# A change to a kernel

A Trainium2 kernel in Tile. Each change is traced through the code before it is run; then its result is given, and at the end why.

## The inputs

From the reference program:

~~~python
D_MODEL = 1024
BATCH = 1
SEQ = 256
DEPTH = 2
GRID_W = 64
CTX_LEN = 256
EPS = 1e-6
POOL_WINDOWS = (2, 4, 8, 16)
POOL_GROUPS = 4
POOL_GROUP_DIM = D_MODEL // 16
POOL_WIDTH = POOL_GROUPS * POOL_GROUP_DIM
SGU_CHUNK = 128
SGU_HEADS = 4
SGU_HEAD_DIM = D_MODEL // 16
SGU_WIDTH = SGU_HEADS * SGU_HEAD_DIM
NA_HEAD_DIM = 64
NA_HEADS = D_MODEL // 128
NA_WIDTH = NA_HEADS * NA_HEAD_DIM
NA_KH = 8
NA_KW = 16
ROPE_THETA = 10000.0
N_BRANCH = 3
D_FF = 4 * D_MODEL
P_END = POOL_WIDTH
U_END = P_END + SGU_WIDTH
VS_END = U_END + SGU_WIDTH
Q_END = VS_END + NA_WIDTH
K_END = Q_END + NA_WIDTH
V_END = K_END + NA_WIDTH
PROJ_COLS = V_END + N_BRANCH * D_MODEL
SPLIT_POINTS = (P_END, U_END, VS_END, Q_END, K_END, V_END)
N_MIXERS = 3
D_FF_2 = 4 * D_MODEL
NORM_EPS = 1e-6
ROPE_BASE = 10000.0
A_HEADS = 8
A_DQK = D_MODEL // (2 * A_HEADS)
A_DV = D_MODEL // A_HEADS
A_CHUNK = 128
A_IN = 2 * A_HEADS * A_DQK + A_HEADS * A_DV + D_MODEL + 4 * A_HEADS
SWA_HEADS = 16
def setup_inputs(seed=0):
    out = dict(first_inputs(seed))
    for name, value in second_inputs(seed + 1).items():
        if name != "x":
            out[name + "_2"] = value
    return out
def setup_inputs(seed=0):
    import zlib
    import numpy as np
    out = dict(_drawn_inputs(seed))
    spreads = {}
    factors = {'na_rpb': 7.042,
     'norm_mix_2': 6.592,
     'norm_ffn_2': 4.599,
     'mlstm_head_norm_2': 8.0,
     'swa_sink_2': 8.0,
     'final_norm_2': 2.797}
    for name, (base, spread) in spreads.items():
        noise = np.random.default_rng([zlib.crc32(name.encode()), seed]).standard_normal(out[name].shape)
        drawn = base * np.exp(spread * noise) if base else spread * noise
        out[name] = jnp.asarray(drawn.astype(out[name].dtype))
    for name, factor in factors.items():
        out[name] = (out[name] * factor).astype(out[name].dtype)
    return out
~~~

## The kernel

This version passes the check below. Parts that the changes do not touch are left out, as marked.

~~~python
from contextlib import contextmanager, nullcontext
from itertools import cycle
import numpy as np
import ml_dtypes
import concourse.bacc as bacc
import concourse.bass as bass
import concourse.tile as tile
from concourse import mybir
from concourse.bass_utils import run_bass_kernel_spmd
F32 = mybir.dt.float32
F32R = mybir.dt.float32r
BF16 = mybir.dt.bfloat16
# ... lines 13 to 15 left out
P = 128
D = 1024
KT = 8
T = 512
L = 256
# ... lines 21 to 24 left out
CTX, LAT = 0, 1
# ... lines 26 to 38 left out
        for _ in range(self.at.count(self.n)):
# ... lines 40 to 42 left out
        for _ in self.parts:
            pass
class Builder:
    def __init__(self, tc, io, stack):
        self.tc, self.nc, self.io = tc, tc.nc, io
# ... lines 48 to 50 left out
        self.ready, self.late = [], []
# ... lines 52 to 55 left out
        self.cp = pool("consts", bufs=1)
# ... lines 57 to 64 left out
    def t(self, tag, shape=(P, T), dt=F32):
        return self.xp.tile(list(shape), dt, tag=tag, bufs=self.SLOTS[tag], name=self.name(tag))
    def T1(self, shape=(P, L)):
        return self.t("T1", shape)
    def sm(self, n, s="sm"):
        return self.xp.tile([P, n], F32, tag="sm", bufs=24, name=self.name(s))
    def ps(self, tag, shape=(P, T), s=None):
        bufs = {"mm": 2, "mx": 1, "S": 2, "T": 2, "acc": 1}[tag]
        return self.pp.tile(list(shape), F32, tag=tag, bufs=bufs, name=self.name(s or tag))
# ... lines 74 to 78 left out
    def act(self, out, in_, func=AF.Copy, **kw):
        return self.nc.scalar.activation(out, in_, func, **kw)
    def stt(self, out, a, scalar, b, op0, op1):
        return self.nc.vector.scalar_tensor_tensor(out, a, scalar, b, op0, op1)
    def mm(self, out, lhsT, rhs, start=True, stop=True, **kw):
        return self.nc.tensor.matmul(out, lhsT=lhsT, rhs=rhs, start=start, stop=stop, **kw)
    def tr(self, out, in_):
        k = in_.shape[0]
        return self.nc.tensor.transpose(out, in_, self.ident[:k, :k])
# ... lines 88 to 115 left out
    def rows_of(self, pss, tiles, ks_of, xs, r0, r1, a, e, steps=None, strict=False):
# ... lines 117 to 137 left out
    def group(self, tiles, ks_of, xs, cols, evac, steps=None):
# ... lines 139 to 149 left out
    def gemm(self, aps, xs, c0, evac, head=0, tail=0, order=(LAT, CTX), pre=None, mid=None, flush=True):
        kt, n = len(xs), len(aps)
        by_stream = [(L, T)] if c0 else [(s * L, (s + 1) * L) for s in order]
        ks_of = lambda d: range(kt)
        i = 0
        while i < n - tail:
            m = max(head, 1) if i == 0 else 1
            cols = by_stream if m > 1 and not self.ready else [(c0, T)]
            tiles = [(i + j, self.ready.pop(0) if self.ready else self.wload(aps[i + j], kt))
                     for j in range(m)]
            steps = Steps(pre, PRE) if pre and i == 0 else None
            self.group(tiles, ks_of, xs, cols[:1], evac, steps)
            if steps:
                steps.finish()
            for ae in cols[1:]:
                for tile in tiles:
                    self.group([tile], ks_of, xs, [ae], evac)
            if m == 1:
                self.drip()
            i += m
        if flush:
            self.flush()
        if tail:
            tiles = [(i + j, self.wload(aps[i + j], kt)) for j in range(tail)]
            self.last_tiles(tiles, ks_of, xs, by_stream, evac, mid)
    def flush(self):
        late, self.late = self.late, []
        for part in late:
            part()
    def last_tiles(self, tiles, ks_of, xs, by_stream, evac, mid):
        steps = Steps(mid, MID) if mid else None
        for s, cols in enumerate(by_stream):
            for tile in tiles:
                self.group([tile], ks_of, xs, [cols], evac, steps if s else None)
        if steps:
            steps.finish()
    def gemm2(self, aps, xs, c0, evac, tail=0, mid=None):
        n = len(aps)
        for i in range(n - tail):
            w = self.wload(aps[i], 8)
            for j in range(2):
                self.group([(2 * i + j, w)], lambda d: range(4 * (d % 2), 4 * (d % 2) + 4),
                           xs, [(c0, T)], evac)
            self.drip()
        if tail:
            tiles = [(2 * i + j, w) for i, w in
                     [(i, self.wload(aps[i], 8)) for i in range(n - tail, n)] for j in range(2)]
            by_stream = [(L, T)] if c0 else [(L, T), (0, L)]
            self.last_tiles(tiles, lambda d: range(4 * (d % 2), 4 * (d % 2) + 4), xs,
                            by_stream, evac, mid)
    def gemm_rows(self, aps, n, xs, banks, evac, between=None, c0=0):
        pss = [self.ps(tag)[:, :n] for tag in banks]
        m = 8 // len(aps)
        for i, ap in enumerate(aps):
            wh, wl = self.ready.pop(0) if self.ready else self.wload(ap, m * n // P)
            for c, ps in enumerate(pss, c0 // P):
                for j in range(m):
                    k = i * m + j
                    xh, xl = (x[:, c * P:(c + 1) * P] for x in xs[k])
                    rh, rl = (x[:, j * n:(j + 1) * n] for x in (wh, wl))
                    self.mm(ps, xh, rh, start=(k == 0), stop=False)
                    self.mm(ps, xh, rl, start=False, stop=False)
                    self.mm(ps, xl, rh, start=False, stop=(k == KT - 1))
                if k == KT - 1:
                    with self.sooner(SOONER):
                        evac(c, ps)
            self.flush()
            if between and 2 * (i + 1) == len(aps):
                between()
            self.drip()
    def load(self, pool, name, shape=None, dt=F32, tag=None):
        src = self.io[name]
# ... lines 222 to 224 left out
    def consts(self):
        nc, cp = self.nc, self.cp
        cs = [self.load(cp, f"c{b}") for b in range(2)]
        self.silu = [cp.tile([P, KT, 2], F32, name=f"silu{b}") for b in range(2)]
        for c, t in zip(cs, self.silu):
            self.act(t, c, AF.Tanh, scale=0.5)
            self.stt(t, t, 1.0, c, ALU.add, ALU.mult)
            nc.vector.tensor_scalar_mul(t, t, 0.5)
        self.ct0 = cp.tile([P, KT, 32], F32, name="ct0")
        nc.vector.memset(self.ct0, 0.0)
        nc.vector.tensor_copy(self.ct0[:, :, 0:2], self.silu[0])
        self.h = cp.tile([P, KT, T], F32, name="h")
        self.sums = cp.tile([P, T], F32, name="sums")
        self.sq_last = {}
        self.ones = cp.tile([P, P], F32, name="ones")
        nc.vector.memset(self.ones, 1.0)
        self.mean = cp.tile([P, 1], F32, name="mean")
        nc.vector.memset(self.mean, 1.0 / D)
# ... lines 243 to 252 stand in the diff
        xs = self.new_xs("A")
        A = cp.tile([P, KT, 2], F32, name="A0_0")
        R = {}
        def squares():
            for s in (LAT, CTX):
                for k in range(KT):
                    self.square(k, s * L, (s + 1) * L, adder=nc.vector)
        def rstd(r, s):
            pr = self.rows(r)
            R[s] = self.T1()
            self.act(R[s], pr)
        def products(half):
            ps = sums[half] = self.ps("acc", (P, L))
            for k in range(KT):
                src = self.io["wfirst"][half, k]
                if half and k < 4:
                    raw = self.t("Y", (P, 2, 512))
                    nc.sync.dma_start(raw, src)
                    raw = [raw[:, i] for i in range(2)]
                else:
                    raw = [self.t("Q" if half else "B") for _ in range(2)]
                    for i in range(2):
                        nc.sync.dma_start(raw[i], src[:, i])
                for g in range(4):
                    ins = self.mm(ps[32 * g:32 * g + 32, :], self.ct0[:, k, :],
                                  raw[g // 2][:, g % 2 * L:g % 2 * L + L],
                                  start=(k == 0), stop=(k == KT - 1))
                if half == 0 and k == 4:
                    with self.tc.issue_after(ins.ins):
                        rs[CTX] = self.variance(CTX)
                        rstd(rs[LAT], LAT)
                if half == 0 and k == KT - 1:
                    with self.tc.issue_after(ins.ins):
                        rstd(rs[CTX], CTX)
                if half and k in (5, 7):
                    second.append(self.wload(ws[1, len(second)], 8, nc.gpsimd))
                yield ins
            if half:
                columns = self.mod_out(0, (0, 1), 4 * half, ps)
                yield
                yield columns()
        def modulated(ks):
            self.norm_scale(0, 0, A, ks)
            for k in ks:
                for s in (LAT, CTX):
                    self.modulate(xs, s, A, self.mod[0][:, 0], R[s], (k,))
# ... lines 299 to 301 left out
        for s, src in ((LAT, "xT"), (CTX, "ctxT")):
            nc.sync.dma_start(self.h[:, :, s * L:(s + 1) * L], self.io[src])
        self.ident = self.load(cp, "ident")
        self.vec = [self.load(cp, "vec0")]
        squares()
        rs[LAT] = self.variance(LAT)
        self.whole(products(0))
        columns = self.mod_out(0, (0, 1), 0, sums[0])
# ... lines 310 to 312 left out
        first.append(self.wload(ws[0, 1], 8))
        modulated(range(1, 4))
        pss = [self.ps(tag) for tag in ("mm", "mm", "mx", "S")]
# ... lines 316 to 321 left out
        def finish(evac):
            self.rows_of(pss, tiles(second), ks_of, xs, 4, KT, 0, T)
            self.take(pss, tiles(second), 0, T, evac)
            self.drip()
        self.vec += [self.load(cp, f"vec{i}") for i in range(1, 4)]
        self.fin = self.load(cp, "fin")
        return xs, finish
    def mod_out(self, i, cgs, f0, ps):
        n = len(cgs)
        rows = self.T1((P, n, P))
        self.act(rows.rearrange("p a b -> p (a b)"), ps)
        def columns():
            pt = self.ps("T", (P, n, P))
            for j, cg in enumerate(cgs):
                ins = self.tr(pt[:, j, :], rows[:, j, :])
                src = pt[:, j, :].rearrange("p (g c) -> p g c", g=4)[:, :, 0:2]
                bias = self.vec[i][:, 16 + cg * 8 + f0:16 + cg * 8 + f0 + 4]
                self.nc.vector.tensor_add(self.mod[i][:, cg, f0:f0 + 4], src,
                                          bias.unsqueeze(2).to_broadcast([P, 4, 2]))
            return ins
        return columns
    def mod_units(self, i, groups):
        w, sc = self.io[f"wmod{i}"], self.silu[i // 2]
        def unit(cg, half, k):
            raw = self.staged(w[cg, k][:, half * 512:half * 512 + 512], 512, cycle(["mraw"]))
            a0, a1 = self.macc[:, 0], self.macc[:, 1]
            alone = i % 2 == 1 and cg >= 2
            if not alone or k % 2 == 0:
                s = LAT if alone else CTX
                if k == 0:
                    self.nc.vector.tensor_scalar_mul(a0, raw, sc[:, k, s:s + 1])
                else:
                    self.stt(a0, raw, sc[:, k, s:s + 1], a0, ALU.mult, ALU.add)
            if not alone or k % 2:
                if k < 2 - (not alone):
                    self.act(a1, raw, scale=sc[:, k, LAT:LAT + 1])
                else:
                    self.act(raw, raw, scale=sc[:, k, LAT:LAT + 1])
# ... lines 360 to 375 stand in the diff
                out += [((i, cg), (lambda cg=cg, half=half, k=k: unit(cg, half, k)))
                        for k in range(KT)]
        return out
    def drip(self):
        self.owed += self.rate
        while self.owed >= 1 and self.pending:
            self.owed -= 1
            self.one()
        self.owed = min(self.owed, 1.0)
    def one(self):
        self.pending.pop(0)[1]()
    def need(self, i, cg):
        while any(key == (i, cg) for key, _ in self.pending):
            self.one()
        self.flush()
    def scales(self, i, which):
        self.need(i, 3 * which)
        self.need(i, 1 + 3 * which)
        a = self.cp.tile([P, KT, 2], F32, name=f"A{i}_{which}")
        self.norm_scale(i, which, a, range(KT))
        return a, self.mod[i][:, 3 * which]
    def norm_scale(self, i, which, a, ks):
        k0, k1 = ks[0], ks[-1] + 1
        g = self.vec[i][:, 8 * which + k0:8 * which + k1].unsqueeze(2)
        self.stt(a[:, k0:k1], self.mod[i][:, 1 + 3 * which, k0:k1], 1.0,
                 g.to_broadcast([P, k1 - k0, 2]), ALU.add, ALU.mult)
    def square(self, k, c0, c1, slot=None, adder=None, **kw):
        slot = c0 // L if slot is None else slot
        sums = self.sums[:, slot * L:(slot + 1) * L]
        sq = sums if k == 0 else self.T1()
# ... lines 406 to 412 left out
    def variance(self, s):
        ps = self.ps("T", (P, 2))
        self.mean_square(ps, s)
        v, r = self.sm(2), self.sm(2)
        self.nc.vector.tensor_scalar(v, ps, EPS, None, ALU.add)
        self.nc.gpsimd.tensor_tensor(r, v, self.m05[:, :2], ALU.pow)
        return r
    def mean_square(self, ps, slot):
        parts = [self.sums[:, slot * L:(slot + 1) * L], self.sq_last.pop(slot)]
        for j in range(2):
            for i, part in enumerate(parts):
                self.mm(ps[:, j:j + 1], part[:, j * P:(j + 1) * P], self.mean,
                        start=(i == 0), stop=(i == 1))
    def rows(self, r):
        n = r.shape[1]
        pr = self.ps("T", (P, n * P))
        for j in range(n):
            self.mm(pr[:, j * P:(j + 1) * P], r[:, j:j + 1].to_broadcast([P, P]), self.ident)
        return pr
    def norm_twice(self, xs, A, S):
        ps = self.ps("T", (P, 4))
        self.mean_square(ps[:, 0:2], LAT)
        self.mean_square(ps[:, 2:4], CTX)
        v, r = self.sm(4), self.sm(4)
        self.nc.vector.tensor_scalar(v[:, 0:2], ps[:, 0:2], EPS, None, ALU.add)
        self.stt(v[:, 2:4], v[:, 0:2], EPS, ps[:, 2:4], ALU.mult, ALU.add)
# ... lines 439 to 441 left out
        R = self.T1()
# ... lines 443 to 449 left out
    def plain_xs(self, A, S):
        xs = []
# ... lines 452 to 456 left out
        def scale(k):
# ... lines 458 to 462 left out
    def norm(self, xs, s, A, S, keep=None):
        v = self.variance(s)
        yield
        R = self.rows(v)
        if s == CTX or keep is not None:
            pr, R = R, self.T1()
            self.act(R, pr)
        if keep is not None:
            keep.append(R)
        self.modulate(xs, s, A, S, R, range(KT))
    def whole(self, parts):
        for _ in parts:
            pass
    def modulate(self, xs, s, A, S, R, ks):
        c0, c1 = s * L, (s + 1) * L
# ... lines 478 to 484 left out
    def new_xs(self, tag, n=KT):
        return [(self.t(tag, dt=F32R), self.t(tag, dt=F32R)) for _ in range(n)]
    def add_to_h(self, g, squares=True, gain=None, then=None):
        def evac(d, ps, c0, c1):
            for s in range(2):
                a, b = max(c0, s * L), min(c1, (s + 1) * L)
                if a < b:
                    hv = self.h[:, d, a:b]
                    self.stt(hv, ps[:, a - c0:b - c0], g[:, d, s:s + 1], hv, ALU.mult, ALU.add)
                    if squares:
                        self.square(d, a, b)
                        if gain is not None:
                            self.square(d, a, b, CTX, scale=gain[:, d:d + 1])
                    if then:
                        then(d)
        return evac
    def mlp(self, i, xs, c0, tag, pre=None, mid=None, before_last=None, gain=None, plain=None):
# ... lines 502 to 506 left out
        def up(q, **kw):
            hs = []
            def evac(j, ps, a, b, bias=0.0):
                n = b - a
                r = self.t("Q")[:, :n]
                self.act(r, ps, AF.Relu, bias=bias)
                sq = self.t("Q")[:, :n]
                self.nc.vector.tensor_mul(sq, r, r)
                if j == len(hs):
                    hs.extend(self.new_xs(tag, 1))
                hi, lo = hs[j]
                self.act(hi[:, a:b], r, AF.Square)
                self.nc.vector.tensor_sub(lo[:, a:b], sq, hi[:, a:b].bitcast(F32))
            aps = [w1[4 * q + j] for j in range(4)]
# ... lines 521 to 540 left out
        up(0, head=3, pre=pre)
# ... lines 542 to 549 left out
        down(7, tail=3, mid=mid)
    def rope(self, dst, src, perm, tab):
        ps = self.ps("T", (P, L))
        self.mm(ps, perm, src)
        t1, t2 = self.T1(), self.T1()
        self.nc.gpsimd.tensor_mul(t1, src, tab[:, 0, :])
        self.nc.vector.tensor_mul(t2, ps, tab[:, 1, :])
        self.nc.vector.tensor_add(dst, t1, t2)
    def to_tokens(self, src, dst, c0):
        n = (T - c0) // P
        pt = self.ps("T", (P, 4, P))
# ... lines 561 to 564 left out
    def put_k(self, kh, kl, c, src):
        for hh in range(2):
            r, o = HALF[hh], HALF[1 - hh]
            self.act(kh[hh][r, c], src[r])
            self.act(kh[hh][o, c], src[r])
            self.nc.vector.tensor_sub(kl[r, c], src[r], kh[hh][r, c].bitcast(F32))
    def put_q(self, q, c, src, scale=1.0):
        for hh in range(2):
            r, o = HALF[hh], HALF[1 - hh]
            self.act(q[r, hh, c], src[r], scale=scale)
            self.stt(q[o, hh, c], src[r], scale, q[r, hh, c].bitcast(F32), ALU.mult, ALU.subtract)
# ... lines 576 to 579 left out
    def attend_lat(self, S, bias, sink=None):
        nc = self.nc
        mx, den = self.sm(4), self.sm(3)
        nc.vector.reduce_max(mx[:, 0:1], S[:, :L], axis=AX.X)
        nc.vector.tensor_tensor_reduce(S[:, L:], S[:, L:], bias, 1.0, mx[:, 0:1],
                                       ALU.add, ALU.max, mx[:, 1:2])
        if sink is None:
            nc.vector.tensor_scalar_mul(mx[:, 2:3], mx[:, 1:2], -1.0)
        else:
            nc.vector.tensor_scalar(mx[:, 2:3], mx[:, 1:2], sink, -1.0, ALU.max, ALU.mult)
        e = self.t("E")
        self.act(e, S, AF.Exp, bias=mx[:, 2:3], accum_out=den[:, 0:1])
        if sink is not None:
            self.act(den[:, 1:2], sink, AF.Exp, bias=mx[:, 2:3])
# ... lines 594 to 596 left out
        pt = self.ps("T", (P, 4, P))
        for b in range(4):
            self.tr(pt[:, b, :], e[:, b * P:(b + 1) * P])
        pT = self.t("W", (P, 4, P))
        self.act(pT, pt)
        return pT
    def attend_ctx(self, q, kh, kl, hh):
        nc = self.nc
        S = self.ps("S", (P, 2, L))
        for qt in range(2):
            self.score(S[:, qt, :], q, slice(qt * P, (qt + 1) * P), kh, kl, hh)
        mx, den = self.sm(4), self.sm(4)
        nc.vector.reduce_max(mx[:, 0:2], S, axis=AX.X)
        nc.vector.tensor_scalar_mul(mx[:, 2:4], mx[:, 0:2], -1.0)
        e = self.t("E")
        for qt in range(2):
            self.act(e[:, qt * L:(qt + 1) * L], S[:, qt, :], AF.Exp, bias=mx[:, 2 + qt:3 + qt],
# ... lines 614 to 619 left out
        pt = self.ps("T", (P, 2, 2, P))
        for qt in range(2):
            for b in range(2):
                self.tr(pt[:, qt, b, :], pn[:, qt, b * P:(b + 1) * P])
        pT = self.t("W", (P, 4, P))
        self.act(pT, pt.rearrange("p a b c -> p (a b) c"))
        return [pT[:, 0:2, :], pT[:, 2:4, :]]
    def weigh(self, o, qt, pts, v, vcols):
        nb = pts[0].shape[1]
        for b in range(nb):
            for hh in range(2):
                self.mm(o[64 * hh:64 * hh + 64, qt, :], v[b][:, vcols[hh]:vcols[hh] + 64],
# ... lines 632 to 635 left out
def block1(b, ph, l, xs, pre, after):
    nc, io = b.nc, b.io
    c0 = 0 if l == 0 else L
    segs = 2 if l == 0 else 1
    swT = b.load(ph, f"swT{l}", tag="swT")
    sgb = b.load(ph, f"sgb{l}", tag="sgb")
    wpl = b.load(ph, f"wpl{l}", tag="wpl")
    if l == 0:
        b.rope1 = b.load(ph, "rope1")
        b.perm1 = b.load(ph, "perm1")
        b.icnt = b.load(ph, "icnt")
    pscale = b.vec[l][:, 64:66]
    b.rate = 0.0 if l else RATES[l][0]
    win = io[f"win{l}"]
    qs, kh, kl = [], [], []
    for _ in range(4):
# ... lines 652 to 673 stand in the diff
        for s in range(c0 // L, 2):
            nc.gpsimd.memset(pads[j][:, s, :PAD], 0.0)
            nc.gpsimd.memset(pads[j][:, s, PAD + L:], 0.0)
        b.act(pads[j][:, c0 // L:, PAD:PAD + L], ps.rearrange("p (s t) -> p s t", t=L))
    u = [b.t("B") for _ in range(2)]
    def evac_first(j, ps, a, e):
        if j < 2:
            b.act(u[j][:, a:e], ps)
        else:
            evac_p(j - 2, ps, a, e)
    vn = {}
    def evac_vs(c, ps):
# ... lines 686 to 688 left out
        nc.vector.tensor_scalar(r[:, 0:1], mv[:, 1:2], EPS, None, ALU.add)
        nc.gpsimd.tensor_tensor(r[:, 1:2], r[:, 0:1], b.m05[:, :1], ALU.pow)
        vn[c] = b.T1()
        nc.vector.tensor_scalar(vn[c], ps, mv[:, 0:1], r[:, 1:2], ALU.subtract, ALU.mult)
    aps = [win[j] for j in (2, 3, 0, 1)] + [io[f"wvs{l}"][j] for j in range(2)]
    if l == 0:
        pre(evac_first)
    else:
        b.gemm(aps[:3], xs, c0, evac_first, head=3)
        b.ready = [b.wload(ap, KT) for ap in aps[3:]]
        b.whole(pre)
        b.gemm(aps[3:4], xs, c0, lambda j, *r: evac_first(j + 3, *r))
    b.gemm_rows(aps[4:], L, xs, ("T", "T", "S", "S")[c0 // P:], evac_vs, c0=c0)
    br = b.new_xs("B", 4)
    b.gemm([win[10 + j] for j in range(2)], xs, 0, evac_k, flush=False)
    for j in range(2):
        pm = b.ps("S", (P, 4, P))
        for c in sorted(vn):
            for hh in range(2):
                hd = 2 * j + hh
                b.mm(pm[64 * hh:64 * hh + 64, c, :], vn[c][:, hd * 64:(hd + 1) * 64], swT[:, hd, :])
        t = b.t("B", (P, 4, P))
        f = c0 // P
        nc.vector.tensor_add(t[:, f:, :], pm[:, f:, :],
                             sgb[:, j, :].unsqueeze(1).to_broadcast([P, 4 - f, P]))
# ... lines 714 to 716 left out
    b.gemm([win[12 + j] for j in range(2)], xs, 0, lambda j, *r: evac_k(j + 2, *r), flush=False)
    pooled = []
    for j in range(2):
        s0 = c0 // L
        p = pads[j][:, s0:]
        lev = b.t("Y", (P, 2, 2, LP))
        x, y = lev[:, 0, s0:], lev[:, 1, s0:]
        eng = nc.gpsimd if j else nc.vector
        add = eng.tensor_add
        add(x[:, :, 1:272], p[:, :, 0:271], p[:, :, 1:272])
        add(y[:, :, 2:270], x[:, :, 1:269], x[:, :, 3:271])
        if j == 1:
            add(x[:, :, 4:268], y[:, :, 2:266], y[:, :, 6:270])
            add(y[:, :, 8:264], x[:, :, 4:260], x[:, :, 12:268])
        t = b.t("B", (P, 2, L))
        for half, sr in ((0, x), (1, y)):
            r0, r1 = 64 * half, 64 * half + 64
            ic = b.icnt[r0:r1, j, :].unsqueeze(1).to_broadcast([64, segs, L])
            eng.tensor_mul(t[r0:r1, s0:], sr[r0:r1, :, PAD:PAD + L], ic)
        eng.tensor_sub(t[:, s0:], t[:, s0:], p[:, :, PAD:PAD + L])
        pooled.append(t.rearrange("p s t -> p (s t)")[:, c0:])
    vt = [b.t("B") for _ in range(4)]
    b.rate = RATES[l][0]
    b.gemm_rows([io[f"wv{l}"][j] for j in range(4)], T, xs, ("S", "S", "mx", "mm"),
                lambda c, ps: b.act(vt[c], ps))
    for j in range(2):
        ps = b.ps("S")[:, c0:]
        b.mm(ps, wpl[:, j, :], pooled[j])
        hi, lo = br[j][0][:, c0:], br[j][1][:, c0:]
# ... lines 746 to 752 stand in the diff
        o = b.ps("acc", (P, 2, P), s="pv")
        for qt in range(2):
            pts, Ss = [], [b.ps("S") for _ in range(2)]
            for hh in range(2):
                b.score(Ss[hh], qs[j], slice(L + qt * P, L + (qt + 1) * P), kh[j], kl[j], hh)
            for hh in range(2):
                bias = b.T1()
# ... lines 760 to 765 stand in the diff
            o = b.ps("acc", (P, 2, P), s="pv")
            for qt in range(2):
                b.weigh(o, qt, [p[qt] for p in pts], vt, vcols)
            b.pair_out(o, a, 0)
        at.append(a)
    y = [t[:, i] for t in [b.t("Y", (P, 2, T)) for _ in range(4)] for i in range(2)]
    n = T - c0
    def gate(col, dst):
        b.gemm([win[col]], xs, c0, lambda j, ps, a, e: b.act(dst, ps, AF.Tanh, scale=0.5))
    for d2 in range(4):
        ds = (2 * d2, 2 * d2 + 1)
        gs = [b.t("G") for _ in range(2)]
# ... lines 778 to 780 left out
        w = b.wload(io[f"wps{l}"][d2], 8)
        for j, d in enumerate(ds):
# ... lines 783 to 785 left out
            b.stt(yd, yd, 1.0, ps, ALU.add, ALU.mult)
            ps = b.ps(next(b.banks))[:, :n]
            b.mm3(ps, w, range(4 * j + 2, 4 * j + 4), br[2:4], c0, T)
            b.stt(tg, tg, 1.0, ps, ALU.add, ALU.mult)
            nc.gpsimd.tensor_add(yd, yd, tg)
    ys = b.new_xs("B")
    for d2 in range(4):
        ds = (2 * d2, 2 * d2 + 1)
        ga = [b.t("G") for _ in range(2)]
        for j, d in enumerate(ds):
            gate(34 + d, ga[j][:, c0:])
# ... lines 797 to 803 stand in the diff
    g1 = b.cp.tile([P, KT, 2], F32, name=f"g1_{l}")
    nc.vector.tensor_scalar_mul(g1, b.mod[l][:, 2], 0.5)
    A, S = b.scales(l, 1)
# ... lines 807 to 818 stand in the diff
    i = 2
    mask = b.load(ph, "cmask", dt=BF16)
    pick = ph.tile([P, 64], F32R, name="pick")
    nc.vector.tensor_add(pick, b.ident[:, :64], b.ident[:, 64:])
    identb = ph.tile([P, P], BF16, name="identb")
    nc.vector.tensor_copy(identb, b.ident)
    win = io["mwin"]
    gb = b.vec[i][:, 64:65]
    b.rate = RATES[i][0]
    hn = b.cp.tile([P, 8], F32, name="hn")
    nc.vector.tensor_scalar_mul(hn, b.vec[i][:, 65:73], 0.5)
    gs = b.t("G")
    kT, qT, kt = ([b.t("Q") for _ in range(2)] for _ in range(3))
    v1 = [b.t("Q", (P, 4, 129)) for _ in range(4)]
    def evac_first(j, ps, a, e):
        if j == 0:
            b.act(gs[:, a:e], ps, AF.Identity, bias=gb)
            return
        b.act(kT[j - 1][:, a:e], ps, scale=0.125)
        if e == T:
            return lambda: b.to_tokens(kT[j - 1], lambda c: kt[j - 1][:, c * P:(c + 1) * P], 0)
    b.gemm([win[24], win[4], win[5]], xs, 0, evac_first, head=3,
           order=(CTX, LAT), pre=pre)
# ... lines 842 to 849 left out
    ax = b.t("E")
    b.stt(ax[64:], gs[64:], -1.0, gs[64:], ALU.mult, ALU.min)
    b.act(ax[64:], ax[64:], AF.Exp)
    b.act(ax[64:], ax[64:], AF.Ln, bias=b.ones[64:, 0:1])
    lf = row("E")
    b.stt(lf[0:32], gs[64:96], 0.0, ax[64:96], ALU.min, ALU.subtract)
    b.stt(fore(lf[32:64]), back(gs[96:128]), 0.0, back(ax[96:128]), ALU.min, ALU.subtract)
    bt, e = row("W"), row("W")
    for j in range(4):
        c = slice(j * P, (j + 1) * P)
        nc.vector.tensor_tensor_scan(bt[:, c], b.ones[:64], lf[:, c], 0.0, ALU.mult, ALU.add)
# ... lines 861 to 863 left out
    M = row("W")
    m0 = ph.tile([64, 5], F32, name="m0")
    nc.vector.memset(m0, 0.0)
    for j in range(4):
        c = slice(j * P, (j + 1) * P)
        nc.vector.tensor_tensor_scan(M[:, c], b.ones[:64], e[:, c], m0[:, j:j + 1],
                                     ALU.mult, ALU.max)
# ... lines 871 to 873 left out
    b.act(nM[:64], M, scale=-1.0)
    b.stt(nM[64:], M, -1.0, nM[:64].bitcast(F32), ALU.mult, ALU.subtract)
# ... lines 876 to 881 left out
    dg = b.t("E", (64, 8, 64))
    nc.vector.tensor_mul(dg, b.ident[:64, :64].unsqueeze(1).to_broadcast([64, 8, 64]),
                         md.rearrange("p a b -> p (a b)").unsqueeze(2).to_broadcast([64, 8, 64]))
# ... lines 885 to 887 left out
    def to_cols(src, n):
        nat = row("E")
        nc.vector.tensor_copy(nat[0:32], src[0:32])
        nc.vector.tensor_copy(fore(nat[32:64]), back(src[32:64]))
        pt = b.ps("T", (P, 4, 64))
        for c in range(4):
            b.tr(pt[:, c, :], nat[:, c * P:(c + 1) * P])
        b.act(cols[:, n], pt)
    def spread():
        pb = b.ps("T")
        b.mm(pb, b.ones[:64], dg.rearrange("p a b -> p (a b)"))
        b.act(bc.rearrange("p a b c -> p (a b c)"), pb)
        for hh in range(2):
            r = slice(64 * hh, 64 * hh + 64)
# ... lines 902 to 904 left out
        ws = row("W")
        nc.vector.memset(ws[:, 3 * P:], 0.0)
        for j in range(3):
            c = slice(j * P, (j + 1) * P)
            b.act(ws[:, c], e[:, c], AF.Exp, bias=nml[:, j:j + 1])
# ... lines 910 to 912 left out
        b.act(mt, mt, AF.Exp, scale=-1.0)
        to_cols(mt, 2)
    own = cycle(["mx", "acc"])
    b.banks = cycle(["mm"])
    def project(hf):
        if hf == 0:
            kT, qT, kt, v1 = first
        else:
            kT, qT = (b.t("Y", (P, 2, T)) for _ in range(2))
            kT, qT = ([x[:, i] for i in range(2)] for x in (kT, qT))
            kt = [b.t("Q") for _ in range(2)]
            v1 = [x[:, i] for x in [b.t("Y", (P, 2, 4, 129)) for _ in range(2)] for i in range(2)]
        def evac_k(j, ps, a, e):
            b.act(kT[j][:, a:e], ps, scale=0.125)
            if e == T:
                return lambda: b.to_tokens(kT[j], lambda c: kt[j][:, c * P:(c + 1) * P], 0)
        if hf:
            b.gemm([win[6 + j] for j in range(2)], xs, 0, evac_k)
        b.gemm([win[2 * hf + j] for j in range(2)], xs, 0,
# ... lines 932 to 938 stand in the diff
    def states(hf, kt, v1):
        Cs = [b.t("Q", (P, 2, 2, 129)) for _ in range(3)]
        for dr in range(2):
            for j in range(3):
                c = chunk[dr][j]
                kw = b.T1((P, 4, 64))
                for p in range(2):
                    r0 = 32 * dr + 4 * hf + 2 * p
                    nc.gpsimd.tensor_mul(
                        kw[:, 2 * p:2 * p + 2, :],
                        kt[p][:, c * P:(c + 1) * P].rearrange("p (h d) -> p h d", d=64),
                        cols[:, 1, c, r0:r0 + 2].unsqueeze(2).to_broadcast([P, 2, 64]))
                for p in range(2):
                    pc = b.ps(next(own), (P, 129), s="kv")
                    for hh in range(2):
                        b.mm(pc[64 * hh:64 * hh + 64, :], kw[:, 2 * p + hh, :],
# ... lines 955 to 957 left out
                    else:
                        b.stt(Cs[j][:, dr, p, :], Cs[j - 1][:, dr, p, :],
                              dcol[:, j, dr, 2 * hf + p:2 * hf + p + 1], pc, ALU.mult, ALU.add)
        return Cs
    def heads(hf, kT, qT, v1, Cs):
        hs = [b.t("B", (P, 4, P)) for _ in range(4)]
        for h4 in range(4):
            hd, j, hb = 4 * hf + h4, h4 // 2, 64 * (h4 % 2)
            r = slice(hb, hb + 64)
            if h4 % 2 == 0:
                Ss = [b.ps("S", (P, 4, P)) for _ in range(2)]
                for c in range(4):
                    cc = slice(c * P, (c + 1) * P)
                    for S, rr in zip(Ss, HALF):
                        b.mm(S[:, c, :], kT[j][rr, cc], qT[j][rr, cc])
            S = Ss[h4 % 2]
            for dr in range(2):
                rr = 32 * dr + hd
                step = chunk[dr]
                pm = b.ps("T")
                b.mm(pm, pick[:, rr:rr + 1].to_broadcast([P, P]), (fore, back)[dr](nM))
                qs = b.t("E")
                for c in range(4):
                    if step[c]:
                        cc = slice(c * P, (c + 1) * P)
                        b.act(qs[r, cc], pm[r, cc], AF.Exp, bias=bc[r, 0, step[c], rr:rr + 1])
                for cc in ((slice(P, T),), (slice(0, P), slice(2 * P, T)))[dr]:
                    nc.vector.tensor_mul(qs[r, cc], qs[r, cc], qT[j][r, cc])
                b.mm(pm, identb, mask[:, dr, :].unsqueeze(1).to_broadcast([P, 4, P]), start=False, stop=True, skip_group_check=True)
                W = b.t("W", (P, 4, P))
                for c in range(4):
                    b.act(W[:, c, :], pm[:, c * P:(c + 1) * P], AF.Exp,
                          bias=cols[:, 0, c, rr:rr + 1])
                nc.vector.tensor_mul(W, W, S)
                for c2 in range(2):
                    pn = b.ps(next(own), (P, 2, 129), s="num")
                    for cc in range(2):
                        c = 2 * c2 + cc
                        b.mm(pn[:, cc, :], W[:, c, :], v1[c][:, h4, :],
                             start=True, stop=(step[c] == 0))
                        if step[c]:
                            b.mm(pn[:, cc, :], qs[r, c * P:(c + 1) * P],
# ... lines 1000 to 1002 left out
                    b.stt(dn[:, 2:4], dn[:, 0:2], -1.0, dn[:, 0:2], ALU.mult, ALU.max)
# ... lines 1004 to 1006 left out
                    for cc in range(2):
                        dst = hs[2 * c2 + cc][:, h4, :]
                        if dr == 0:
                            b.act(dst, pn[:, cc, :P], scale=dn[:, 4 + cc:5 + cc])
                        else:
                            b.stt(dst, pn[:, cc, :P], dn[:, 4 + cc:5 + cc], dst,
                                  ALU.mult, ALU.add)
        for c in range(4):
            ss, rs = b.sm(4), b.sm(8)
            for h4 in range(4):
                jk = b.T1((P, P))
                b.act(jk, hs[c][:, h4, :], AF.Square, accum_out=ss[:, h4:h4 + 1])
            nc.vector.tensor_scalar(rs[:, 0:4], ss, 1.0 / P, EPS, ALU.mult, ALU.add)
# ... lines 1020 to 1049 stand in the diff
    nc, io = b.nc, b.io
    i = 3
    rope2 = b.load(ph, "rope2")
    perm2 = b.load(ph, "perm2")
    band = b.load(ph, "band")
    sink = b.load(ph, "sink")
    win = io["swin"]
    kh = [b.t("Q", dt=F32R) for _ in range(4)]
    kl = [b.t("Q", dt=F32R) for _ in range(2)]
# ... lines 1059 to 1087 stand in the diff
        if t < 7:
            project(t + 1)
        a = b.new_xs("A", 1)[0]
        vcols = [(2 * (t // 4) + hh) * 64 for hh in range(2)]
        o = b.ps("acc", (P, 2, P), s="pv")
        for qt in range(2):
            Ss = [b.ps("S") for _ in range(2)]
            for hh in range(2):
                g = t // 4
                b.score(Ss[hh], qs[t], slice(qt * P, (qt + 1) * P), kh[2 * g:2 * g + 2], kl[g], hh)
# ... lines 1098 to 1103 stand in the diff
    b.wlow = nc.vector
    A, S = b.scales(i, 1)
    rs, scale = b.plain_xs(A, S)
    b.gemm2([io["swout"][1, d] for d in range(4)], at[4:], L,
            b.add_to_h(b.mod[i][:, 2], then=scale), tail=1)
    xs, R = b.new_xs("B"), []
    b.mlp(i, xs, L, "A", pre=b.norm(xs, LAT, A, S, R), plain=(rs, R))
def build(tc, io):
    from contextlib import ExitStack
    with ExitStack() as stack:
        b = Builder(tc, io, stack)
        nc = tc.nc
        b.consts()
        b.pending = [u for i in range(4) for u in b.mod_units(i, range(0 if i else 2, 6))]
        xs, finish = b.start(io["wup0"])
        def follow(i, tag):
            st = {}
            def mid():
                st["AS"] = b.scales(i, 0)
                st["xs"] = b.new_xs(tag)
                yield from b.norm(st["xs"], LAT, *st["AS"])
            def pre():
                return b.norm(st["xs"], CTX, *st["AS"])
            return st, pre, mid()
        with tc.tile_pool(name="b1", bufs=1) as ph:
            st, pre, mid = follow(1, "A")
            block1(b, ph, 0, xs, finish, dict(mid=mid))
            xs2 = []
            def own_context():
                nc.sync.dma_start(b.h[:, :, :L], io["ctx2T"])
                for k in range(KT):
                    b.square(k, 0, L)
                A, S = b.scales(2, 0)
                xs2.extend(b.new_xs("A"))
                b.whole(b.norm(xs2, CTX, A, S))
                nc.vector.tensor_mul(A[:, :, LAT], A[:, :, LAT], b.fin[:, :KT])
                xs2.append((A, S))
            block1(b, ph, 1, st["xs"], pre(), dict(before_last=own_context, gain=b.fin))
        A, S = xs2.pop()
        with tc.tile_pool(name="b2", bufs=1) as ph:
            st, pre, mid = follow(3, "B")
            block2_mlstm(b, ph, xs2, b.norm_twice(xs2, A, S), dict(mid=mid))
        with tc.tile_pool(name="b3", bufs=1) as ph:
            block2_swa(b, ph, st["xs"], pre())
        R = b.rstd_rows(LAT)
        for k in range(KT):
            t = b.T1()
            b.stt(t, b.h[:, k, L:], b.fin[:, 8 + k:9 + k], R, ALU.mult, ALU.mult)
            nc.sync.dma_start(io["out"][:, k, :], t)
# ... lines 1153 to 1255 left out
    f["mwout"] = _tiles(a["mlstm_w_out_2"][0])
# ... lines 1257 to 1270 left out
def kernel(**inputs):
    arrays = _layout({n: np.asarray(v) for n, v in inputs.items()})
    nc = bacc.Bacc("TRN2", target_bir_lowering=False, num_devices=1)
    io = {n: nc.dram_tensor(n + "_in", v.shape, mybir.dt.from_np(v.dtype),
                            kind="ExternalInput").ap() for n, v in arrays.items()}
    io["out"] = nc.dram_tensor("out_T", (P, KT, L), F32, kind="ExternalOutput").ap()
# ... lines 1277 to 1281 left out
~~~

## The check

Each version is built for the chip and then run in the instruction-level simulator with its race detector on. The run must end, and the outputs must be finite and agree with the reference within bounds. A version can fail by a data race, a semaphore race, a deadlock, NaN or inf, wrong values, a read of memory that it has not written, or a refusal by the build. The simulator fills memory that was never written with NaN and refuses most reads of bytes that still belong to an earlier tile. Tile gives a tile its slot at its first write; tiles of one tag take their slots in the order in which the code first writes them, while other ready work may be reordered; a deadlock over slots is found when the kernel is built.

## Change 1, to the kernel above

~~~diff
--- before.py
+++ after.py
@@ -243,10 +243,6 @@
         self.m05 = cp.tile([P, 8], F32, name="m05")
         nc.vector.memset(self.m05, -0.5)
         self.macc = cp.tile([P, 2, 512], F32, name="macc")
-        self.sel = cp.tile([P, 2, 32], F32, name="sel")
-        nc.vector.memset(self.sel, 0.0)
-        for c in range(2):
-            nc.vector.memset(self.sel[:, c, c:c + 1], 1.0)
         self.mod = [cp.tile([P, 6, KT, 2], F32, name=f"mod{i}") for i in range(4)]
     def start(self, ws):
         nc, cp = self.nc, self.cp
@@ -360,16 +356,18 @@
                     self.nc.gpsimd.tensor_add(a1, a1, raw)
             if k < KT - 1:
                 return
-            ps = self.ps("acc", (P, P))
+            ps = self.ps("acc", (P, 4, 2))
             if alone:
                 self.nc.gpsimd.tensor_add(a0, a0, a1)
-            cs = (LAT,) if alone else (CTX, LAT)
-            for c in cs:
+            s0, f0 = (LAT if alone else CTX), 4 * half
+            for s in range(s0, 2):
                 for g in range(4):
-                    self.mm(ps[32 * g:32 * g + 32, :], self.sel[:, c, :],
-                            (a0, a1)[0 if alone else c][:, g * P:(g + 1) * P],
-                            start=(c == cs[0]), stop=(c == cs[-1]))
-            self.late.append(self.mod_out(i, (cg,), 4 * half, ps))
+                    self.mm(ps[:, g, s:s + 1], (a0, a1)[0 if alone else s][:, g * P:(g + 1) * P],
+                            self.ones[:, 0:1])
+            bias = self.vec[i][:, 16 + cg * 8 + f0:16 + cg * 8 + f0 + 4]
+            self.nc.vector.tensor_add(self.mod[i][:, cg, f0:f0 + 4],
+                                      ps[:, :, s0:].to_broadcast([P, 4, 2]),
+                                      bias.unsqueeze(2).to_broadcast([P, 4, 2]))
         out = []
         for cg in groups:
             for half in range(2):
@@ -652,22 +650,25 @@
         kh.append([b.t("Q", dt=F32R) for _ in range(2)])
         kl.append(b.t("Q", dt=F32R))
     def evac_k(j, ps, a, e):
-        t = b.T1()
-        b.act(t, ps[:, L:])
-        b.put_k(kh[j], kl[j], slice(0, L), ps[:, :L])
+        t = b.t("E")
+        b.act(t, ps)
         def rest():
             k = b.T1()
-            b.rope(k, t, b.perm1, b.rope1)
+            b.rope(k, t[:, L:], b.perm1, b.rope1)
+            b.put_k(kh[j], kl[j], slice(0, L), t[:, :L])
             b.put_k(kh[j], kl[j], slice(L, T), k)
         return rest
     def evac_q(j, ps, a, e):
-        q, t, k = b.t("Y", (P, 2, T), F32R), b.T1(), b.T1()
-        b.act(t, ps[:, L - a:], scale=0.125)
-        if c0 == 0:
-            b.put_q(q, slice(0, L), ps[:, :L], 0.125)
-        b.rope(k, t, b.perm1, b.rope1)
-        b.put_q(q, slice(L, T), k)
+        q, t = b.t("Y", (P, 2, T), F32R), b.t("W")
+        b.act(t[:, a:], ps, scale=0.125)
         qs.append(q)
+        def rest():
+            k = b.T1()
+            b.rope(k, t[:, L:], b.perm1, b.rope1)
+            if c0 == 0:
+                b.put_q(q, slice(0, L), t[:, :L])
+            b.put_q(q, slice(L, T), k)
+        return rest
     pads = b.t("Y", (P, 2, 2, LP))
     pads = [pads[:, j] for j in range(2)]
     def evac_p(j, ps, a, e):
@@ -746,7 +747,7 @@
         b.act(hi, ps, scale=pscale[:, j:j + 1])
         b.stt(lo, ps, pscale[:, j:j + 1], hi.bitcast(F32), ALU.mult, ALU.subtract)
     at = []
-    b.gemm([win[6 + j] for j in range(4)], xs, c0, evac_q)
+    b.gemm([win[6 + j] for j in range(4)], xs, c0, evac_q, flush=False)
     for j in range(4):
         a = b.new_xs("Q", 1)[0]
         vcols = (2 * j * 64, (2 * j + 1) * 64)
@@ -760,6 +761,7 @@
                 nc.sync.dma_start(bias, io[f"rpb{l}"][2 * j + hh, qt])
                 pts.append(b.attend_lat(Ss[hh], bias))
             b.weigh(o, qt, pts, vt, vcols)
+            b.flush()
         b.pair_out(o, a, L)
         if l == 0:
             pts = [b.attend_ctx(qs[j], kh[j], kl[j], hh) for hh in range(2)]
@@ -797,7 +799,7 @@
         def evac_a(j, ps, a, e):
             d, t = ds[j], ga[j][:, c0:]
             b.stt(t, t, 1.0, ps, ALU.add, ALU.mult)
-            nc.gpsimd.tensor_add(t, t, y[d][:, c0:])
+            (nc.vector if d > 5 else nc.gpsimd).tensor_add(t, t, y[d][:, c0:])
             b.split(t, ys[d][0][:, c0:], ys[d][1][:, c0:])
         b.gemm2([io[f"wao{l}"][d2]], at, c0, evac_a)
     b.need(l, 2)
@@ -807,12 +809,12 @@
     aps = [io[f"wo{l}"][d] for d in range(8)]
     xs = b.new_xs("A")
     if l == 0:
-        b.gemm(aps, ys, c0, b.add_to_h(g1), tail=3, mid=b.norm(xs, LAT, A, S))
+        b.gemm(aps, ys, c0, b.add_to_h(g1), head=3, tail=3, mid=b.norm(xs, LAT, A, S))
         b.mlp(l, xs, c0, "B", pre=b.norm(xs, CTX, A, S), **after)
     else:
         rs, scale = b.plain_xs(A, S)
         R = []
-        b.gemm(aps, ys, c0, b.add_to_h(g1, then=scale), tail=3)
+        b.gemm(aps, ys, c0, b.add_to_h(g1, then=scale), head=3, tail=3)
         b.mlp(l, xs, c0, "B", pre=b.norm(xs, LAT, A, S, R), plain=(rs, R), **after)
 def block2_mlstm(b, ph, xs, pre, after):
     nc, io = b.nc, b.io
@@ -932,7 +934,7 @@
                lambda j, ps, a, e: b.act(qT[j][:, a:e], ps))
         for c in range(4):
             nc.gpsimd.memset(v1[c][:, :, P:P + 1], 1.0)
-        b.gemm_rows([io["mwv"][hf, j] for j in range(4)], T, xs, ("mm", "mm", "S", "S"),
+        b.gemm_rows([io["mwv"][hf, j] for j in range(4)], T, xs, ("S", "S", "mm", "mm"),
                     lambda c, ps: b.act(v1[c][:, :, 0:P], ps.rearrange("p (h d) -> p h d", d=P)),
                     None if hf else spread)
         return kT, qT, kt, v1
@@ -1020,30 +1022,33 @@
             nc.gpsimd.tensor_tensor(rs[:, 4:8], rs[:, 0:4], b.m05[:, :4], ALU.pow)
             nc.vector.tensor_mul(hs[c], hs[c], rs[:, 4:8].unsqueeze(2).to_broadcast([P, 4, P]))
         return hs
-    def gates_out():
-        go = [b.t("B") for _ in range(8)]
-        b.gemm([win[16 + j] for j in range(8)], xs, 0,
-               lambda j, ps, a, e: b.act(go[j][:, a:e], ps, AF.Tanh, scale=0.5))
-        return go
+    def gates_out(hs):
+        ys = b.new_xs("A")
+        def evac(hd, ps, a, e):
+            go = b.t("B")
+            b.act(go, ps, AF.Tanh, scale=0.5)
+            def rest():
+                pt = b.ps("S")
+                for c in range(4):
+                    b.tr(pt[:, c * P:(c + 1) * P], hs[hd // 4][c][:, hd % 4, :])
+                t = b.t("E")
+                b.stt(t, go, 1.0, pt, ALU.add, ALU.mult)
+                b.act(ys[hd][0], t, scale=hn[:, hd:hd + 1])
+                b.stt(ys[hd][1], t, hn[:, hd:hd + 1], ys[hd][0].bitcast(F32),
+                      ALU.mult, ALU.subtract)
+            return rest
+        b.gemm([win[16 + j] for j in range(8)], xs, 0, evac)
+        return ys
     prj = project(0)
     hs = [heads(0, prj[0], prj[1], prj[3], states(0, prj[2], prj[3]))]
     prj = project(1)
     hs.append(heads(1, prj[0], prj[1], prj[3], states(1, prj[2], prj[3])))
-    go = gates_out()
-    ys = b.new_xs("A")
-    for hd in range(8):
-        pt = b.ps("S")
-        for c in range(4):
-            b.tr(pt[:, c * P:(c + 1) * P], hs[hd // 4][c][:, hd % 4, :])
-        t = b.t("E")
-        b.stt(t, go[hd], 1.0, pt, ALU.add, ALU.mult)
-        b.act(ys[hd][0], t, scale=hn[:, hd:hd + 1])
-        b.stt(ys[hd][1], t, hn[:, hd:hd + 1], ys[hd][0].bitcast(F32), ALU.mult, ALU.subtract)
+    ys = gates_out(hs)
     b.banks = cycle(["mm", "mm", "mx"])
     b.need(i, 2)
     A, S = b.scales(i, 1)
     xs = b.new_xs("B")
-    b.gemm([io["mwout"][d] for d in range(8)], ys, 0, b.add_to_h(b.mod[i][:, 2]), tail=3,
+    b.gemm([io["mwout"][d] for d in range(8)], ys, 0, b.add_to_h(b.mod[i][:, 2]), head=3, tail=3,
            mid=b.norm(xs, LAT, A, S))
     b.mlp(i, xs, 0, "A", pre=b.norm(xs, CTX, A, S), **after)
 def block2_swa(b, ph, xs, pre):
@@ -1059,29 +1064,31 @@
     vt = [b.t("Q", (P, 2, L)) for _ in range(2)]
     vt = [t[:, i] for t in vt for i in range(2)]
     def evac_k(j, ps, a, e):
-        if a < L:
-            b.put_k(kh[2 * j:2 * j + 2], kl[j], slice(0, L), ps[:, :L - a])
-        if e > L:
-            t, k = b.T1(), b.T1()
-            b.act(t, ps[:, max(L - a, 0):])
-            def rest():
+        t = b.T1()
+        b.act(t, ps)
+        def rest():
+            k = t
+            if a == L:
+                k = b.T1()
                 b.rope(k, t, perm2, rope2)
-                b.put_k(kh[2 * j:2 * j + 2], kl[j], slice(L, T), k)
-            return rest
-    def query(ps):
-        t, q = b.T1(), b.T1()
+            b.put_k(kh[2 * j:2 * j + 2], kl[j], slice(a, e), k)
+        return rest
+    def query(_, ps, a, e):
+        t, out = b.T1(), b.t("Q", (P, 2, L), F32R)
         b.act(t, ps, scale=0.125)
-        b.rope(q, t, perm2, rope2)
-        out = b.t("Q", (P, 2, L), F32R)
-        b.put_q(out, slice(0, L), q)
-        return out
+        qs.append(out)
+        def rest():
+            q = b.T1()
+            b.rope(q, t, perm2, rope2)
+            b.put_q(out, slice(0, L), q)
+        return rest
     b.gemm([win[8 + j] for j in range(2)], xs, 0, evac_k, head=2, pre=pre, flush=False)
-    b.gemm_rows([io["swv"][j] for j in range(2)], L, xs, ("mm", "mm", "mx", "S"),
+    b.gemm_rows([io["swv"][j] for j in range(2)], L, xs, ("S", "S", "mm", "mm"),
                 lambda c, ps: b.act(vt[c], ps))
     at = []
     qs = []
     def project(t):
-        b.gemm([win[t]], xs, L, lambda _, ps, a, e: qs.append(query(ps)))
+        b.gemm([win[t]], xs, L, query, flush=False)
     b.wlow = nc.gpsimd
     project(0)
     for t in range(8):
@@ -1098,6 +1105,7 @@
             pts = [b.attend_lat(Ss[hh], band[:, qt, :],
                                 sink[:, 2 * t + hh:2 * t + hh + 1]) for hh in range(2)]
             b.weigh(o, qt, pts, vt, vcols)
+            b.flush()
         b.pair_out(o, a, L)
         at.append(a)
     b.gemm2([io["swout"][0, d] for d in range(4)], at[:4], L, b.add_to_h(b.mod[i][:, 2], False))
~~~

### Trace

1. Inventory, in diff order.
- Constants: `self.sel` goes.
- `unit` in `mod_units`: "acc" PSUM tile is now (P, 4, 2), filled by N=1 matmuls against `self.ones[:, 0:1]`. `mod` is written at once instead of through `self.late`.
- `block1.evac_k`: full-width copy in tag "E", both `put_k` calls move to `rest`. `evac_q`: copy in "W", rope and `put_q` move to `rest`.
- q gemm: `flush=False`, with `b.flush()` after each `weigh` of the `attend_lat` loop.
- `evac_a`: VectorE add for d > 5.
- `wo` and `mwout` gemms: `head=3`.
- `mwv` and `swv`: banks ("S","S","mm","mm").
- `gates_out`: transposes and `ys` writes move into late parts, with `ys` in tag "A" and `go` in "B".
- SWA: `evac_k` copies and delays everything; `query` is delayed; a flush follows each `weigh`.

2. `sel`. The printed users were only the removed matmuls. `mod_out` stays for `start`, which uses `ct0`. A use in unprinted lines cannot be seen.

3. Modulation arithmetic. For g=0, the stationary operand is `a0[:, 0:128]` and the moving operand is ones [128,1], so `ps[p,0,s]` is the sum over partitions of a[., p]. The last trip, g=3, covers 384:512. The old path gave row sums that were then transposed, which is the same number at [p, g]. Not alone: s runs 0,1 and picks a0 (CTX) and a1 (LAT), matching `sc[:, k, s:s+1]`. Alone: s0=1, only s=1 runs, reading a0 after `tensor_add(a0, a0, a1)`. Is an unwritten PSUM column read? The add reads `ps[:, :, 1:]`, shape [P,4,1], broadcast to 2, so only written columns are read. The CTX column then holds the LAT value instead of bias only. For i=1 and 3 with cg >= 2, later work on h has c0 = L, so that column is not consumed in a result.

4. PSUM rules for those matmuls. Each has the default start and stop. The Trainium skill's PSUM page says `first_mm` clears bits and not data, so eight single-shot groups in one bank keep their values. The add has one PSUM input, and `bias` is in SBUF. Is `self.vec[i]` loaded? `start` loads vec0 before `products` and the rest before it returns. Block 0's 64 units come first in `pending`, so no i >= 1 unit reads `vec` early.

5. Can "acc" (one buffer) deadlock? Units run from `drip` and `need`. In `block1` attention there is neither while `o` is live. In SWA, `project(t + 1)` drips before `o` is allocated. The new mid-attention flush runs late parts that use "T" and T1, never "acc". Units no longer append to `late`.

6. `evac_k` in `block1`. The gemm passes c0=0 with m=1, so ps is 512 wide and `t` is fully written. `rest` ropes `t[:, L:]` and puts `t[:, :L]`. `put_k`'s subtraction now has two SBUF inputs, `src[r]` and `kh[hh][r, c]`, on the same partitions r, so the differing-quadrant hazard does not arise. The last k part (j=3) is flushed inside the `wv` gemm_rows, before any score.

7. `evac_q`. l=0: a=0, t[:, 0:512] is written at scale 0.125, and `put_q` then uses scale 1.0. The scale is applied once. l=1: a=256, t[:, 256:] is written, and the `if c0 == 0` guard keeps the unwritten half unread. `put_q` inputs again share r.
Is each q written before use? `group`'s body is left out, so where it flushes is unseen. Parts of tile j run no later than the next group if it flushes there, as the k gemms with `flush=False` suggest. Then only q3 is pending at attention j=0, and the flush after its first `weigh` writes it, while j=3 reads it.

8. Slots in that window. t3 holds a "W" slot while two `pT` tiles are written. With two slots, pT1 would wait on t3's release. The rope needs a "T" bank after pt0 and pt1; pt0 is freed by pT0's copy, so rope can run as ready work and free t3. The mLSTM's `bt`, `e` and `M` rows also suggest at least three slots. No cycle either way. "Y" first-write order stays q0..q3.

9. Flush between `weigh` calls: o[:, 0, :] is complete before it, o[:, 1, :] starts after, and rope uses another bank. No accumulation bits are cut.

10. `evac_a`: both operands are SBUF at partition 0, legal on VectorE.

11. `head=3`. l=0: tiles 0..2 run LAT in one group over three banks, then CTX singly; tiles 3,4 are full width; 5..7 are the tail. `square` order per slot is k=0,1,2,3,4,5,6,7 in each stream, so `sums` is initialised by k=0 before additions and k=7 is last. l=1: `by_stream` has one entry and cols[1:] is empty, so `then(d)` runs once per d. mLSTM resets banks to mm, mm, mx before `mwout`, giving three banks. Three simultaneous weights are already needed by other head=3 gemms.

12. Banks for row gemms: "S" and "mm" have two buffers each, so four simultaneous tiles fit. Late parts and `spread` use "T"; a unit uses "acc". None wants a held bank.

13. `gates_out` is the sharp place. xs also has tag "A", from `own_context`, and `ys` is now first written while later gate gemms still read xs. If "A" has only 16 slots, `ys[0][0]` waits until gemm 7 has read xs. Does gemm 7 in turn wait on `ys`? `t` in "E" is held by the blocked writes, so later `stt` stall and both "S" banks fill with `pt`. The gate matmuls need only "mm", weights and xs. "mm" is emptied by Tanh into `go`. "B" formerly held 8 hs plus 8 go at once, so all eight `go` can be written without any `stt`. Thus gemms 2..7 are independent ready work and may pass the blocked transposes; xs is then freed and `ys` proceeds in order. Were `wload` to stage in "E" a cycle could form, but that body is left out.

14. Values there: `go` is full (a=0, e=T), `hs[hd // 4][c]` indexing matches the old loop, and each call has its own `go` and `hd`. The gemm's final flush writes ys[7] before `mwout`.

15. SWA `evac_k`: head=2 with `ready` empty gives streams (256,512), then (0,256), each ps 256 wide, matching T1. LAT takes rope, CTX uses t directly, and both go to `slice(a, e)`. A non-empty `ready` would give width 512, but no printed line leaves one. The last CTX part flushes in the `swv` gemm_rows.

16. SWA `query`: `project(0)` leaves its part late, and `project(1)`'s group runs it before attention 0, on the same reading of `group` as step 7. q(t+1) is written at the flush after qt=0 of t and read at t+1. At t=7 nothing is pending. `qs` gets its tile in order.

17. Weighing. No certain fault was found. The riskiest access is the early `ys` write into tag "A" while xs is live, closed by `go = b.t("B")` with eight slots free, which lets the gate gemms finish. The remaining doubt is a slot deadlock there or in unseen `group` and `wload` behaviour. The forecast is a pass.

Verdict before the run: it passes the check (chance of passing: 77 in 100).

### Result

The version passed the check.

## Why change 1 passed

A near version read memory that it had not written, or went out of bounds:

~~~text
RuntimeError: Attempt to read data for sbuf tensor mod1_92 (id: 18) accessed memory that's partially uninitialized
~~~

From that version to this one:

~~~diff
--- before.py
+++ after.py
@@ -366,6 +366,7 @@
                             self.ones[:, 0:1])
             bias = self.vec[i][:, 16 + cg * 8 + f0:16 + cg * 8 + f0 + 4]
-            self.nc.vector.tensor_add(self.mod[i][:, cg, f0:f0 + 4, s0:], ps[:, :, s0:],
-                                      bias.unsqueeze(2).to_broadcast([P, 4, 2 - s0]))
+            self.nc.vector.tensor_add(self.mod[i][:, cg, f0:f0 + 4],
+                                      ps[:, :, s0:].to_broadcast([P, 4, 2]),
+                                      bias.unsqueeze(2).to_broadcast([P, 4, 2]))
         out = []
         for cg in groups:
@@ -747,5 +748,5 @@
         b.stt(lo, ps, pscale[:, j:j + 1], hi.bitcast(F32), ALU.mult, ALU.subtract)
     at = []
-    b.gemm([win[6 + j] for j in range(4)], xs, c0, evac_q)
+    b.gemm([win[6 + j] for j in range(4)], xs, c0, evac_q, flush=False)
     for j in range(4):
         a = b.new_xs("Q", 1)[0]
@@ -761,4 +762,5 @@
                 pts.append(b.attend_lat(Ss[hh], bias))
             b.weigh(o, qt, pts, vt, vcols)
+            b.flush()
         b.pair_out(o, a, L)
         if l == 0:
@@ -1087,5 +1089,5 @@
     qs = []
     def project(t):
-        b.gemm([win[t]], xs, L, query)
+        b.gemm([win[t]], xs, L, query, flush=False)
     b.wlow = nc.gpsimd
     project(0)
@@ -1104,4 +1106,5 @@
                                 sink[:, 2 * t + hh:2 * t + hh + 1]) for hh in range(2)]
             b.weigh(o, qt, pts, vt, vcols)
+            b.flush()
         b.pair_out(o, a, L)
         at.append(a)
~~~

The easiest place to break is the column that a lone unit does not compute. For i=1 or 3 and cg >= 2, `s0` is LAT, so only `ps[:, :, 1:]` is written. Later readers still take whole tiles: `nc.vector.tensor_scalar_mul(g1, b.mod[l][:, 2], 0.5)` at l=1 reads [P, 8, 2], and `norm_scale` reads both columns of `self.mod[i][:, 1 + 3 * which, k0:k1]`. The near version wrote `self.mod[i][:, cg, f0:f0 + 4, s0:]`, so column CTX of those groups never had a writer. Its message names `mod1_92` as partly uninitialized, but not the reading instruction; the `g1` multiply or `norm_scale` is likely.

This version writes all of `self.mod[i][:, cg, f0:f0 + 4]`, and `ps[:, :, s0:].to_broadcast([P, 4, 2])` fills both columns from the one written PSUM column. The deciding rule, that every byte a VectorE instruction reads must have been written, comes from the check and the message. The LAT value in column CTX is harmless: in block 1 the results using these groups start at c0 = L, and the last block works on LAT. The old path filled the column too, with zero plus bias, through `mod_out`.

On a chip. No chip run of this version is shown, and a pass in the simulator leaves that open.

The trace in hindsight. The forecast was right. Step 3 decided it: it found the PSUM slice fully written and the broadcast filling CTX with the LAT value. It did not ask which instructions read whole `mod` tiles, so the real danger, an SBUF column with no writer, was closed only in passing, and step 17 named a different risk. Step 1 misstates one detail: in `block1.evac_k` only the `put_k` for columns 0 to L moves into `rest`, since the one for L to T was already there. That slip changes nothing in the later steps. Steps 7 and 16 rested on the unprinted body of `group`, step 8 on a guessed count of "W" slots, and step 13 on unprinted slot counts and `wload`. The pass settles that these waits form no build-time deadlock and that the queries are written before the scores read them in the simulated run.

To carry over. When a write is narrowed to the columns that carry meaning, list every reader that takes the whole tile, even where the extra column never reaches a result, and check that each column still has a writer.
